# A change to a kernel

A Trainium2 kernel in raw Bass. Each change is traced through the code before it is run; then its result is given, and at the end why.

## The inputs

From the reference program:

~~~python
D_MODEL = 1024
BATCH = 1
SEQ = 512
DEPTH = 1
MIX_WIDTH = D_MODEL
CONV_WIDTH = MIX_WIDTH // 2
CONV_GROUPS = 8
CONV_K = 3
MLSTM_HEADS = 4
MLSTM_V_DIM = (MIX_WIDTH - CONV_WIDTH) // MLSTM_HEADS
MLSTM_QK_DIM = MLSTM_V_DIM // 2
CHUNK = 128
D_FF = 2816
FFN_RESIDUAL_SCALE = 0.5
EPS = 1e-6
NEG_INF = -1e30
IN_SIZES = (CONV_WIDTH, CONV_WIDTH, CONV_WIDTH,
            MLSTM_HEADS * MLSTM_QK_DIM, MLSTM_HEADS * MLSTM_QK_DIM,
            MLSTM_HEADS * MLSTM_V_DIM, MLSTM_HEADS * MLSTM_V_DIM,
            2 * MLSTM_HEADS, 2 * MLSTM_HEADS)
W_IN_COLS = sum(IN_SIZES)
N_HEADS = 16
HEAD_DIM = D_MODEL // N_HEADS
D_ATTN = N_HEADS * HEAD_DIM
BLOCK_Q = 128
SB_SCALE = HEAD_DIM ** -0.5
POOL_WINDOWS = (2, 4, 8, 16)
N_POOL_GROUPS = len(POOL_WINDOWS)
D_POOL = D_MODEL
POOL_GROUP_DIM = D_POOL // N_POOL_GROUPS
SPLITS = (D_ATTN, D_ATTN, D_ATTN, D_ATTN, D_POOL, D_POOL, D_MODEL, D_MODEL)
IN_COLS = sum(SPLITS)
_drawn_inputs = setup_inputs
def setup_inputs(seed=0):
    out = dict(first_inputs(seed))
    for name, value in second_inputs(seed + 1).items():
        if name != "x":
            out[name + "_2"] = value
    return out
def setup_inputs(seed=0):
    import zlib
    import numpy as np
    out = dict(_drawn_inputs(seed))
    spreads = {}
    factors = {'conv_b': 4.475,
     'gate_i_bias': 8.0,
     'mlstm_norm': 3.189,
     'norm_ffn2_post': 3.614,
     'norm_gain_2': 8.0,
     'b_ada_2': 8.0,
     'pool_scale_2': 8.0}
    for name, (base, spread) in spreads.items():
        noise = np.random.default_rng([zlib.crc32(name.encode()), seed]).standard_normal(out[name].shape)
        drawn = base * np.exp(spread * noise) if base else spread * noise
        out[name] = __import__('jax').numpy.asarray(drawn.astype(out[name].dtype))
    for name, factor in factors.items():
        out[name] = (out[name] * factor).astype(out[name].dtype)
    return out
~~~

## The kernel

This version passes the check below. Parts that the changes do not touch are left out, as marked.

~~~python
import concourse.bass as bass
from concourse import mybir
from contextlib import ExitStack
fp32 = mybir.dt.float32
f32r = mybir.dt.float32r
bf16 = mybir.dt.bfloat16
ALU = mybir.AluOpType
ACT = mybir.ActivationFunctionType
P = 128
T = 512
TB = T // P
D = 1024
KD = D // P
FF = 2816
KF = FF // P
SLOT = 2048
# ... lines 17 to 22 stand in the diff
CONV = 512
QO, KO, VO, OO, GO = 3 * CONV, 3 * CONV + 256, 3 * CONV + 512, 3 * CONV + 1024, 3 * CONV + 1536
# ... lines 25 to 27 left out
NFI = 2 * FF // CB
NFO = KF // 2
S_F1I = 0
S_F1O = S_F1I + NFI
S_MIX = S_F1O + NFO
S_MO = S_MIX + 12
S_F2I = S_MO + 4
S_F2O = S_F2I + NFI
S_ATT = S_F2O + NFO
S_POOL = S_ATT + 2 * PAIRS
S_FIN = S_POOL + 9
S_OUT = S_FIN + 16
S_END = S_OUT + 4
# ... lines 41 to 57 left out
        self.engine, self.sem, self.base, self.n, self.i, self.per = engine, sem, 0, 0, None, 0
# ... lines 59 to 63 left out
    def link(self, instruction):
        self.n += 1
        at = self.base + self.n
        if self.i is not None:
            at = self.i * self.per + at
        instruction.then_inc(self.sem, 1)
        self.engine.wait_ge(self.sem, at)
def program(nc, a, out):
    with ExitStack() as ctx:
        keep = ctx
        def sb(name, shape, dt=fp32, where=None):
            return (where or keep).enter_context(nc.sbuf_tensor(name, shape, dt))
        def sem(name):
            return ctx.enter_context(nc.semaphore(name))
        xT = sb("xT", [P, KD, T])
        ah = sb("ah", [P, KD, T], f32r)
        al = sb("al", [P, KD, T], f32r)
        raw = [sb(f"raw{i}", [P, SLOT]) for i in range(2)]
        wh = [sb(f"wh{i}", [P, SLOT], f32r) for i in range(2)]
# ... lines 83 to 88 stand in the diff
        maskF = sb("maskF", [P, P])
        maskB = sb("maskB", [P, P])
        identb = sb("identb", [P, P], bf16)
        maskS = sb("maskS", [P, P], bf16)
        zero1 = sb("zero1", [P, 1])
        par_rows = sb("par_rows", [P, P])
        par = sb("par", [P, P])
# ... lines 96 to 98 left out
        mod = sb("mod", [P, 24])
        gmod = sb("gmod", [P, KD])
        cT = sb("cT", [P, TB, 64])
        invc = sb("invc", [P, 4, 16])
        h7 = sb("h7", [P, T])
# ... lines 104 to 109 stand in the diff
            ada = sb("ada", [P, 3 * D], where=phase)
        with ExitStack() as phase:
            xtok = sb("xtok", [P, TB, D], where=phase)
        with ExitStack() as phase:
            outS = sb("outS", [P, TB, D], where=phase)
        with ExitStack() as phase:
            E = sb("E", [P, 2, TB, T], where=phase)
            Sx = sb("Sx", [P, TB, T], where=phase)
            Mb = sb("Mb", [P, 4, T], where=phase)
            Nm = sb("Nm", [P, 4, T], where=phase)
            mrow = sb("mrow", [64, T], where=phase)
            erow = sb("erow", [64, T], where=phase)
# ... lines 122 to 124 left out
            kS = sb("kS", [P, T], where=phase)
            cgS = sb("cgS", [P, 2, T], where=phase)
            ux = sb("ux", [P, 2, T + 2], where=phase)
# ... lines 128 to 139 stand in the diff
            gah = sb("gah", [P, KD, T], f32r, where=phase)
            gal = sb("gal", [P, KD, T], f32r, where=phase)
            with ExitStack() as inner:
# ... lines 143 to 168 left out
        ps = ctx.enter_context(nc.psum_tensor("ps", [P, 8, T], fp32))
        raw_full = [sem(f"raw_full{i}") for i in range(2)]
        hi_done, lo_done = sem("hi_done"), sem("lo_done")
# ... lines 172 to 180 stand in the diff
        h7_done = sem("h7_done")
        sc_done, ada_in, ada_step, ada_mm, mod_done = sem("sc_done"), sem("ada_in"), sem("ada_step"), sem("ada_mm"), sem("mod_done")
        act_self, dve_self, pool_self = sem("act_self"), sem("dve_self"), sem("pool_self")
        gpad, gw_hi, gw_lo, gate_mm = sem("gpad"), sem("gw_hi"), sem("gw_lo"), sem("gate_mm")
        z_done, abs_done, ln_done, rows_done, erow_done = sem("z_done"), sem("abs_done"), sem("ln_done"), sem("rows_done"), sem("erow_done")
# ... lines 186 to 189 left out
        y_done = sem("y_done")
        att_init = sem("att_init")
        q_mm, sig_done, w_done, t_mm, thi_done, tlo_done = sem("q_mm"), sem("sig_done"), sem("w_done"), sem("t_mm"), sem("thi_done"), sem("tlo_done")
        v_mm, vhi_done, vlo_done, pv_mm, ga_done, gah_done, gal_done = sem("v_mm"), sem("vhi_done"), sem("vlo_done"), sem("pv_mm"), sem("ga_done"), sem("gah_done"), sem("gal_done")
        qe_done, ke_done, ve_done, sz_done, zs_done = sem("qe_done"), sem("ke_done"), sem("ve_done"), sem("sz_done"), sem("zs_done")
# ... lines 195 to 201 stand in the diff
        col, n_par = {}, 0
        for name, rows in vectors:
            col[name] = n_par
            n_par += rows
        def pcol(name, k):
            return par[:, col[name] + k:col[name] + k + 1]
# ... lines 208 to 224 left out
        def _(sp):
# ... lines 226 to 234 left out
            def ffn(base_in, w_in, base_out, w_out):
                with sp.Fori(0, NFI // 2) as i:
                    gate, up = sp.snap(i * CB), sp.snap(i * CB + FF)
                    sp.wait_ge(lo_done, i * 2 + max(base_in - 1, 0))
                    load(base_in, w_in[:, :, bass.ds(gate, CB)])
                    sp.wait_ge(lo_done, i * 2 + base_in)
                    load(base_in + 1, w_in[:, :, bass.ds(up, CB)])
                with sp.Fori(0, NFO // 2) as i:
                    chunk = [sp.snap(i * 4), sp.snap(i * 4 + 2)]
                    for j in range(2):
                        sp.wait_ge(lo_done, i * 2 + (base_out + j - 1))
                        load(base_out + j, w_out[:, bass.ds(chunk[j], 2), :])
                sp.wait_ge(lo_done, base_out + NFO - 2)
                load(base_out + NFO - 1, w_out[:, 2 * (NFO - 1):2 * NFO, :])
# ... lines 249 to 275 left out
            with sp.Fori(1, 5) as c:
                at = [sp.snap(c * CB + (c0 - CB)) for c0 in (6 * D, 0, 7 * D, 0)]
                for j, w in enumerate((WHI, WBA, WHI, WBB)):
                    sp.wait_ge(lo_done, c * 4 + (S_FIN + j - 5))
                    load(S_FIN + j, w[:, :, bass.ds(at[j], CB)])
# ... lines 281 to 290 stand in the diff
            landed[n] = landed.get(n - 2, 0) + 16 * (2 if n in double else 1)
        @block.gpsimd
        def _(pool):
            chain = Chain(pool, pool_self)
# ... lines 295 to 314 left out
            with pool.Fori(0, 3 * KD) as j:
# ... lines 316 to 321 left out
                chain.link(nc.gpsimd.tensor_tensor(ada_raw[:, 0:2, :], ada_raw[:, 0:2, :], ada_raw[:, 2:4, :], ALU.add))
                nc.gpsimd.tensor_tensor(ada[:, bass.ds(j * P, P)], ada_raw[:, 0, :], ada_raw[:, 1, :],
                                        ALU.add).then_inc(ada_step, 1)
# ... lines 325 to 331 stand in the diff
            nc.gpsimd.memset(gl[:].bitcast(fp32), 0.0).then_inc(gpad, 1)
            pool.wait_ge(slot_used, S_ATT)
# ... lines 334 to 345 left out
        for s in MSLOTS:
# ... lines 347 to 353 stand in the diff
        def _(act):
            chain = Chain(act, act_self)
            at = 0
            for name, rows in vectors:
                act.dma_start(par_rows[at:at + rows, :], flat(a[name]).rearrange("(r p) -> r p", p=P)).then_inc(par_in, 16)
# ... lines 359 to 366 left out
            def hi(n, i=0):
                step = landed[n] - landed[n - 2] if n >= 2 else 16
                act.wait_ge(raw_full[n % 2], i * step + landed[n])
# ... lines 370 to 414 stand in the diff
                        unit(j + 2, i)
# ... lines 416 to 434 stand in the diff
                act.wait_ge(wk_mm, work[0])
                source = ps[:, 4 + (work[0] - 1) % 2, :]
                nc.scalar.activation(target, source if view is None else view(source), ACT.Copy, scale=scale).then_inc(wk_free, 1)
            n_slot = 0
            for step in MIXER:
# ... lines 440 to 493 left out
                elif kind == "hn":
# ... lines 495 to 499 left out
                    nc.scalar.activation(tt[:, h, :], tt[:, h, :], ACT.Sqrt).then_inc(hsr_done, 1)
            act.wait_ge(slot_used, S_MO)
# ... lines 502 to 514 stand in the diff
                if kind == "Q":
# ... lines 516 to 521 left out
                elif kind == "V":
                    act.wait_ge(v_mm, r + 1)
                    act.wait_ge(pv_mm, r * 2)
                    bank = ps[:, 6, :].rearrange("p (b d) -> p b d", d=P)
# ... lines 526 to 606 left out
            for j in range(4):
                act.wait_ge(mg_done, j + 1)
# ... lines 609 to 674 stand in the diff
                        unit(j + 2, i)
# ... lines 676 to 694 stand in the diff
                last = nc.vector.tensor_tensor(gl[:, :, cols], gw[:, :, HEADS * q:HEADS * q + HEADS],
# ... lines 696 to 701 stand in the diff
                if kind == "slot":
# ... lines 703 to 719 left out
                    elif what == "bg":
                        dve.wait_ge(slot_used, S_MIX + n_slot)
# ... lines 722 to 728 stand in the diff
                elif kind == "rows":
                    dve.wait_ge(z_done, 1)
                    nc.vector.scalar_tensor_tensor(lrow, zrow, -1.0, zrow, ALU.mult, ALU.min).then_inc(abs_done, 1)
# ... lines 732 to 769 left out
                elif kind == "hn":
# ... lines 771 to 777 left out
                    nc.vector.tensor_tensor(yT[:, 4 + head, :], dt_[:], sgo[:, h, :], ALU.mult).then_inc(y_done, 1)
            for j in range(4):
# ... lines 780 to 792 stand in the diff
                if kind == "Q":
# ... lines 794 to 800 left out
                elif kind == "V":
                    dve.wait_ge(vhi_done, r + 1)
                    bank = ps[:, 6, :].rearrange("p (b d) -> p b d", d=P)
# ... lines 804 to 895 left out
            with dve.Fori(0, 4) as c:
                for j in range(4):
# ... lines 898 to 905 left out
                    elif j == 3:
# ... lines 907 to 910 left out
                        nc.vector.tensor_tensor(mg[:, bass.ds(c * 2, 2), :], m1[:], m2[:], ALU.add).then_inc(mg_done, 1)
            for j in range(4):
                dve.wait_ge(rhi_done, R_OUT + j + 1)
                nc.vector.tensor_tensor(al[:, 2 * j:2 * j + 2, :], mg[:, 2 * j:2 * j + 2, :], ah[:, 2 * j:2 * j + 2, :].bitcast(fp32),
# ... lines 915 to 928 stand in the diff
                nc.tensor.matmul(bank, w[0], m[0], start=start, stop=False)
                nc.tensor.matmul(bank, w[0], m[1], start=False, stop=False)
# ... lines 931 to 945 stand in the diff
                pe.wait_ge(rlo_done, ready)
                for kk in range(2):
                    for c in blocks:
                        if kk == 0 and before:
                            before(c)
                        at = slice(kk * D + c * P, kk * D + (c + 1) * P)
# ... lines 952 to 1001 stand in the diff
                if work[0] > 2:
                    pe.wait_ge(wk_free, work[0] - 2)
                return ps[:, 4 + (work[0] - 1) % 2, :]
            n_slot = 0
            for step in MIXER:
                kind = step[0]
# ... lines 1008 to 1023 stand in the diff
                    for b in range(TB):
                        last = nc.tensor.transpose(bank[:, b * 64:(b + 1) * 64], crow[:, b * P:(b + 1) * P], ident[0:64, 0:64])
# ... lines 1026 to 1046 left out
                elif kind == "mm":
# ... lines 1048 to 1052 left out
                    order = range(TB) if d == 0 else range(TB - 1, -1, -1)
# ... lines 1054 to 1058 left out
                elif kind == "hn":
                    p, h = step[1:]
                    pe.wait_ge(hsq_done, 2 * p + h + 1)
# ... lines 1062 to 1074 stand in the diff
                    i = step[2]
                    idx, n = 4 * h + i, (i + 1) * P
# ... lines 1077 to 1080 left out
                    bank, d = ps[:, 4 + idx % 2, :], slice(DK * h, DK * h + DK)
# ... lines 1082 to 1109 left out
                def steps(k):
                    for step in ATT_STEPS.get(8 * j + k, []):
                        att_step(step, r)
# ... lines 1113 to 1145 left out
            with pe.Fori(0, 4) as c:
                for j, moving in enumerate(((ah, al), (gah, gal), (ah, al), (dh, dl))):
# ... lines 1148 to 1154 left out
                    if j == 3:
# ... lines 1156 to 1171 stand in the diff
    from concourse import mybir as m
# ... lines 1173 to 1182 left out
~~~

## The check

Each version is built for the chip and then run in the instruction-level simulator with its race detector on. The run must end, and the outputs must be finite and agree with the reference within bounds. A version can fail by a data race, a semaphore race, a deadlock, NaN or inf, wrong values, a read of memory that it has not written, or a refusal by the build. The simulator fills memory that was never written with NaN and refuses most reads of bytes that still belong to an earlier tile.

## Change 1, to the kernel above

~~~diff
--- before.py
+++ after.py
@@ -17,6 +17,7 @@
 CB = SLOT // KD
 EPS = 1e-6
 NEG = -1e30
+ORDER = [7, 4, 0, 1, 2, 3, 5, 6]
 HEADS = 4
 DK = 64
 DV = 128
@@ -83,6 +84,9 @@
         wl = [sb(f"wl{i}", [P, SLOT], f32r) for i in range(2)]
         sq = sb("sq", [P, 2, T])
         rstd = sb("rstd", [P, T])
+        r4 = sb("r4", [P, TB])
+        diag = sb("diag", [P, TB, P])
+        scrap = sb("scrap", [P, 4])
         tt = sb("tt", [P, 2, T])
         ident = sb("ident", [P, P])
         ones = sb("ones", [P, P])
@@ -104,6 +108,7 @@
         with ExitStack() as phase:
             hid = sb("hid", [P, KF, T], where=phase)
             sg = sb("sg", [P, 2, T], where=phase)
+            gt = sb("gt", [P, 2, T], where=phase)
             rh = sb("rh", [P, 2, 2, T], f32r, where=phase)
             rl = sb("rl", [P, 2, 2, T], f32r, where=phase)
             ada_raw = sb("ada_raw", [P, KD, P], where=phase)
@@ -128,12 +133,11 @@
             ct = sb("ct", [P, 2, T], where=phase)
             sgo = sb("sgo", [P, 2, T], where=phase)
             hs = sb("hs", [P, 2, T], where=phase)
-            dg = sb("dg", [P, TB, P], where=phase)
             with ExitStack() as inner:
                 gh = sb("gh", [P, KD, P], f32r, where=inner)
                 gl = sb("gl", [P, KD, P], f32r, where=inner)
             yT = sb("yT", [P, KD, T], where=phase)
-        dt_ = h7
+        dt_, dg = h7, diag
         zrow, lrow = E[:, 0, 0, :], E[:, 0, 1, :]
         frow, brow, crow = E[0:64, 0, 2, :], E[0:64, 0, 3, :], E[0:64, 1, 0, :]
         with ExitStack() as phase:
@@ -172,9 +176,12 @@
         slot_used = sem("slot_used")
         x_in, par_in = sem("x_in"), sem("par_in")
         const_done, par_cols, par_ready = sem("const_done"), sem("par_cols"), sem("par_ready")
-        xt_mm, xt_free = sem("xt_mm"), sem("xt_free")
+        xt_mm = sem("xt_mm")
         x_ready = sem("x_ready")
         sq_done, sum_acc, var_done, rstd_done = sem("sq_done"), sem("sum_acc"), sem("var_done"), sem("rstd_done")
+        diag_done, rb_done = sem("diag_done"), sem("rb_done")
+        bank_done = sem("bank_done")
+        gt_done, ut_done = sem("gt_done"), sem("ut_done")
         t_done, ah_done, a_ready = sem("t_done"), sem("ah_done"), sem("a_ready")
         silu_done, hid_ready = sem("silu_done"), sem("hid_ready")
         rhi_done, rlo_done = sem("rhi_done"), sem("rlo_done")
@@ -195,7 +202,7 @@
         u_in, zsig, zb_done, d_done, dhi_done, dlo_done = sem("u_in"), sem("zsig"), sem("zb_done"), sem("d_done"), sem("dhi_done"), sem("dlo_done")
         pw_mm, yb_t, ybh_done, ybl_done = sem("pw_mm"), sem("yb_t"), sem("ybh_done"), sem("ybl_done")
         sm_done, m_done, mg_done = sem("sm_done"), sem("m_done"), sem("mg_done")
-        ot_mm, ot_done, out_done = sem("ot_mm"), sem("ot_done"), sem("out_done")
+        ot_mm, ota_done, otv_done, out_done = sem("ot_mm"), sem("ota_done"), sem("otv_done"), sem("out_done")
         vectors = [("norm_ffn1_pre", 8), ("norm_ffn1_post", 8), ("norm_mix_pre", 8), ("norm_mix_post", 8),
                    ("norm_ffn2_pre", 8), ("norm_ffn2_post", 8), ("norm_gain_2", 8), ("final_gain_2", 8),
                    ("c_2", 8), ("b_ada_2", 24), ("pool_scale_2", 8), ("conv_w", 12), ("conv_b", 4), ("mlstm_norm", 4)]
@@ -281,10 +288,13 @@
             for j in range(4):
                 sp.wait_ge(lo_done, S_OUT + j - 1)
                 load(S_OUT + j, WHO[:, 2 * j:2 * j + 2, :])
-            sp.wait_ge(ot_done, KD)
-            for b in range(TB):
-                sp.dma_start(out[0, b * P:(b + 1) * P, :], outS[:, b, :]).then_inc(out_done, 16)
-            sp.wait_ge(out_done, 16 * TB)
+            view = out.rearrange("o (b p) c -> p (o b) c", p=P)
+            half = slice(0, D // 2), slice(D // 2, D)
+            sp.wait_ge(ota_done, 3)
+            sp.wait_ge(otv_done, 5)
+            for c in half:
+                sp.dma_start(view[:, :, c], outS[:, :, c]).then_inc(out_done, 16)
+            sp.wait_ge(out_done, 16 * 2)
         double = {S_MIX + j for j, s in enumerate(MSLOTS) if s[2] == "qk"} | set(range(S_ATT, S_POOL + 2))
         landed = {}
         for n in range(S_END):
@@ -325,7 +335,6 @@
                 pool.wait_ge(ada_step, j + 1)
             chain.leave(3 * KD)
             pool.wait_ge(slot_used, S_MIX)
-            pool.wait_ge(ada_mm, 1)
             nc.gpsimd.memset(gh[:].bitcast(fp32), 0.0)
             nc.gpsimd.memset(ux[:, :, 0:1], 0.0)
             nc.gpsimd.memset(ux[:, :, T + 1:T + 2], 0.0)
@@ -347,7 +356,11 @@
             tally[s[2] in DVE_EVAC] += 1
             evacuated.append((pf_dve if s[2] in DVE_EVAC else pf_act, tally[s[2] in DVE_EVAC]))
         R_F1, R_MO, R_F2, R_OUT = 0, NFO, NFO + 4, 2 * NFO + 4
-        LAST = [7, 0, 1, 2, 3, 4, 5, 6]
+        def whole(o, last, j):
+            return (bank_done, 7 * o + j + 1) if j < 7 else (slot_used, last + 1)
+        T_OF = {1: 0, 2: 1, 3: 2, 5: 3, 6: 4, 7: 5}
+        OUT_ORDER = ORDER[1:] + ORDER[:1]
+        OUT_ACT, OUT_DVE = [1, 4, 7], [0, 2, 3, 5, 6]
         def span(direction, b):
             return (b * P, T) if direction == 0 else (0, (b + 1) * P)
         @block.scalar
@@ -370,45 +383,59 @@
                 if n >= 2:
                     act.wait_ge(slot_used, i * 2 + (n - 1))
                 nc.scalar.activation(wh[n % 2][:], raw[n % 2][:], ACT.Copy).then_inc(hi_done, 1)
-            def squares(stage, ready, order=range(KD), banks=False):
-                for j, k in enumerate(order):
+            def squares(stage, ready, banks=False):
+                for j, k in enumerate(ORDER):
                     ready(j, k)
                     if 8 * stage + j >= 2:
                         act.wait_ge(sum_acc, 8 * stage + j - 1)
                     source = xT[:, k, :] if not banks else ps[:, k, :] if k < 7 else h7[:]
                     nc.scalar.activation(sq[:, j % 2, :], source, ACT.Square).then_inc(sq_done, 1)
+            def root(stage):
                 act.wait_ge(var_done, stage + 1)
-                nc.scalar.activation(rstd[:], rstd[:], ACT.Sqrt).then_inc(rstd_done, 1)
+                nc.scalar.activation(r4[:], r4[:], ACT.Sqrt).then_inc(rstd_done, 1)
+            def load_root(n):
+                nc.scalar.activation(scrap[:, n:n + 1], zero1[:], ACT.Sqrt)
             def pre_norm(stage, pre, x_stage, shift=False):
                 squares(stage, lambda j, k: act.wait_ge(x_ready, 8 * x_stage + j + 1))
-                for k in range(KD):
-                    act.wait_ge(t_done, 8 * stage + k + 1)
+                root(stage)
+                for j, k in enumerate(ORDER):
+                    act.wait_ge(t_done, 8 * T_OF[stage] + j + 1)
                     if shift:
-                        nc.scalar.activation(ah[:, k, :], tt[:, k % 2, :], ACT.Identity, bias=mod[:, k:k + 1]).then_inc(ah_done, 1)
+                        nc.scalar.activation(ah[:, k, :], tt[:, j % 2, :], ACT.Identity, bias=mod[:, k:k + 1]).then_inc(ah_done, 1)
                     else:
-                        nc.scalar.activation(ah[:, k, :], tt[:, k % 2, :], ACT.Copy).then_inc(ah_done, 1)
-            def post_norm(stage, last):
+                        nc.scalar.activation(ah[:, k, :], tt[:, j % 2, :], ACT.Copy).then_inc(ah_done, 1)
+            def scaled_hi(pre, x_stage, gain):
+                for j, k in enumerate(ORDER):
+                    act.wait_ge(x_ready, 8 * x_stage + j + 1)
+                    nc.scalar.activation(ah[:, k, :], xT[:, k, :], ACT.Copy, scale=pcol(gain, k)).then_inc(ah_done, 1)
+            def post_norm(stage, o, last):
+                load_root(o)
                 def ready(j, k):
-                    if j == 0:
-                        act.wait_ge(slot_used, last + 1)
                     if k == 7:
-                        act.wait_ge(h7_done, (stage + 1) // 2)
+                        act.wait_ge(h7_done, o + 1)
+                    else:
+                        act.wait_ge(*whole(o, last, j))
                 squares(stage, ready, banks=True)
-            def out_hi(first, j, source, target, ready):
-                ready()
-                nc.scalar.activation(target, source, ACT.Copy).then_inc(rhi_done, 1)
-            def ffn(f, base_in, base_out):
-                with act.Fori(0, NFI // 2) as i:
-                    hi(base_in + 2, i)
-                    act.wait_ge(hid_ready, i + f * NFO)
-                    nc.scalar.activation(sg[:], ps[:, 0:2, :], ACT.Silu).then_inc(silu_done, 1)
-                    hi(base_in + 3, i)
+                root(stage)
+            def ffn(f, stage, base_in, base_out):
                 def unit(j, i=0):
                     act.wait_ge(hid_ready, i * 2 + (f * NFO + j + 1))
-                    act.wait_ge(slot_used, i * 2 + (base_out + j - 1))
+                    if j >= 2:
+                        act.wait_ge(slot_used, i * 2 + (base_out + j - 1))
                     nc.scalar.activation(rh[:, j % 2, :, :], hid[:, bass.ds(i * 4 + 2 * j, 2), :], ACT.Copy).then_inc(rhi_done, 1)
-                unit(0)
-                unit(1)
+                def pair(i, units=()):
+                    hi(base_in + 2, i)
+                    if isinstance(i, int) and i == 0:
+                        root(stage)
+                    for j in units:
+                        unit(j)
+                    act.wait_ge(gt_done, i + (f * NFO + 1))
+                    nc.scalar.activation(sg[:], gt[:], ACT.Silu).then_inc(silu_done, 1)
+                    hi(base_in + 3, i)
+                pair(0)
+                with act.Fori(1, NFO - 1) as i:
+                    pair(i)
+                pair(NFO - 1, (0, 1))
                 with act.Fori(0, 4) as i:
                     for j in range(2):
                         hi(base_out + j + 2, i)
@@ -416,19 +443,22 @@
                 hi(base_out + 10)
                 unit(10)
                 hi(base_out + 11)
-                hi(base_out + 12)
             hi(0)
+            act.wait_ge(par_ready, 1)
+            scaled_hi(0, 0, "norm_ffn1_pre")
             hi(1)
-            act.wait_ge(par_ready, 1)
+            squares(0, lambda j, k: None)
             nc.scalar.activation(sc[:], par[:, col["c_2"]:col["c_2"] + KD], ACT.Silu).then_inc(sc_done, 1)
-            pre_norm(0, 0, 0)
-            ffn(0, S_F1I, S_F1O)
-            post_norm(1, S_MIX - 1)
+            act.wait_ge(const_done, 1)
+            load_root(3)
+            ffn(0, 0, S_F1I, S_F1O)
+            post_norm(1, 0, S_MIX - 1)
             act.wait_ge(gpad, 1)
             for q in range(4):
                 instruction = nc.scalar.activation(gh[:, :, 32 * q:32 * q + HEADS], gw[:, :, HEADS * q:HEADS * q + HEADS], ACT.Copy)
             instruction.then_inc(gw_hi, 1)
             pre_norm(2, 1, 1)
+            hi(S_MIX + 1)
             work = [0]
             def from_work(target, view=None, scale=1.0):
                 work[0] += 1
@@ -502,13 +532,16 @@
             for j in range(4):
                 act.wait_ge(pf_dve if j < 2 else y_done, 2 * (j + 1) if j < 2 else 2 * (j - 1))
                 nc.scalar.activation(ah[:, 2 * j:2 * j + 2, :], yT[:, 2 * j:2 * j + 2, :], ACT.Copy).then_inc(rhi_done, 1)
-            for j in range(4):
+            for j in range(3):
                 hi(S_MO + j + 2)
-            post_norm(3, S_F2I - 1)
-            pre_norm(4, 2, 2)
-            ffn(1, S_F2I, S_F2O)
-            post_norm(5, S_ATT - 1)
+            post_norm(3, 1, S_F2I - 1)
+            scaled_hi(2, 2, "norm_ffn2_pre")
+            hi(S_F2I + 1)
+            squares(4, lambda j, k: None)
+            ffn(1, 4, S_F2I, S_F2O)
+            post_norm(5, 2, S_ATT - 1)
             pre_norm(6, 3, 3, shift=True)
+            hi(S_ATT + 1)
             act.wait_ge(att_init, 1)
             def att_step(step, r):
                 kind, h = step[0], step[1] if len(step) > 1 else 0
@@ -609,66 +642,101 @@
                 nc.scalar.activation(ah[:, 2 * j:2 * j + 2, :], mg[:, 2 * j:2 * j + 2, :], ACT.Copy).then_inc(rhi_done, 1)
             for j in range(2):
                 hi(S_OUT + j + 2)
-            squares(7, lambda j, k: act.wait_ge(x_ready, 8 * 4 + j + 1), order=LAST)
-            for k in range(KD):
-                act.wait_ge(ot_mm, k + 1)
-                nc.scalar.activation(outS[:, :, k * P:(k + 1) * P], ps[:, 4 + k % 2, :].rearrange("p (b d) -> p b d", d=P),
-                                     ACT.Copy).then_inc(ot_done, 1)
+            load_root(3)
+            squares(7, lambda j, k: act.wait_ge(x_ready, 8 * 4 + j + 1))
+            root(7)
+            for n in OUT_ACT:
+                act.wait_ge(ot_mm, n + 1)
+                k = OUT_ORDER[n]
+                for b in range(TB):
+                    last = nc.scalar.activation(outS[:, b, k * P:(k + 1) * P], ps[:, k, b * P:(b + 1) * P], ACT.Copy, scale=r4[:, b:b + 1])
+                last.then_inc(ota_done, 1)
         @block.vector
         def _(dve):
             chain = Chain(dve, dve_self)
             def lo(n, i=0):
                 dve.wait_ge(hi_done, i * 2 + (n + 1))
                 nc.vector.tensor_tensor(wl[n % 2][:], raw[n % 2][:], wh[n % 2][:].bitcast(fp32), ALU.subtract).then_inc(lo_done, 1)
-            def variance(stage):
+            def variance(stage, bank, spread=True):
                 dve.wait_ge(sum_acc, 8 * stage + 8)
-                chain.link(nc.vector.tensor_scalar(rstd[:], ps[:, 7, :], 1.0 / D, EPS, ALU.mult, ALU.add))
-                nc.vector.reciprocal(rstd[:], rstd[:]).then_inc(var_done, 1)
+                chain.link(nc.vector.tensor_scalar(r4[:], ps[:, bank, 0:TB], 1.0 / D, EPS, ALU.mult, ALU.add))
+                nc.vector.reciprocal(r4[:], r4[:]).then_inc(var_done, 1)
                 dve.wait_ge(rstd_done, stage + 1)
+                if spread:
+                    nc.vector.tensor_tensor(diag[:], ident[:].unsqueeze(1).to_broadcast([P, TB, P]),
+                                            r4[:].unsqueeze(2).to_broadcast([P, TB, P]), ALU.mult).then_inc(diag_done, 1)
+                    dve.wait_ge(rb_done, stage + 1)
             def pre_norm(stage, pre, gain, shift=False):
-                variance(stage)
-                def scaled(k):
-                    if k >= 2:
-                        dve.wait_ge(a_ready, 8 * pre + k - 1)
-                    nc.vector.scalar_tensor_tensor(tt[:, k % 2, :], xT[:, k, :], gain(k), rstd[:], ALU.mult, ALU.mult).then_inc(t_done, 1)
+                variance(stage, 4)
+                def scaled(j):
+                    if j >= 2:
+                        dve.wait_ge(a_ready, 8 * pre + j - 1)
+                    k = ORDER[j]
+                    nc.vector.scalar_tensor_tensor(tt[:, j % 2, :], xT[:, k, :], gain(k), ps[:, 4, :], ALU.mult, ALU.mult).then_inc(t_done, 1)
                 scaled(0)
-                for k in range(KD):
-                    if k + 1 < KD:
-                        scaled(k + 1)
-                    dve.wait_ge(ah_done, 8 * pre + k + 1)
+                for j, k in enumerate(ORDER):
+                    if j + 1 < KD:
+                        scaled(j + 1)
+                    dve.wait_ge(ah_done, 8 * pre + j + 1)
                     if shift:
-                        nc.vector.scalar_tensor_tensor(al[:, k, :], tt[:, k % 2, :], mod[:, k:k + 1], ah[:, k, :].bitcast(fp32),
+                        nc.vector.scalar_tensor_tensor(al[:, k, :], tt[:, j % 2, :], mod[:, k:k + 1], ah[:, k, :].bitcast(fp32),
                                                        ALU.add, ALU.subtract).then_inc(a_ready, 1)
                     else:
-                        nc.vector.tensor_tensor(al[:, k, :], tt[:, k % 2, :], ah[:, k, :].bitcast(fp32), ALU.subtract).then_inc(a_ready, 1)
-            def post_norm(stage, last, gain, factor, x_stage):
-                dve.wait_ge(slot_used, last + 1)
+                        nc.vector.tensor_tensor(al[:, k, :], tt[:, j % 2, :], ah[:, k, :].bitcast(fp32), ALU.subtract).then_inc(a_ready, 1)
+            def scaled_lo(j, pre, gain):
+                k = ORDER[j]
+                dve.wait_ge(ah_done, 8 * pre + j + 1)
+                nc.vector.scalar_tensor_tensor(al[:, k, :], xT[:, k, :], pcol(gain, k), ah[:, k, :].bitcast(fp32),
+                                               ALU.mult, ALU.subtract).then_inc(a_ready, 1)
+            def post_norm(stage, o, last, gain, factor, x_stage, after=None):
+                dve.wait_ge(*whole(o, last, 0))
                 nc.vector.tensor_copy(h7[:], ps[:, 7, :]).then_inc(h7_done, 1)
-                variance(stage)
-                def scaled(k):
-                    if k >= 2:
-                        dve.wait_ge(x_ready, 8 * x_stage + k - 1)
-                    nc.vector.scalar_tensor_tensor(tt[:, k % 2, :], ps[:, k, :] if k < 7 else h7[:], pcol(gain, k), rstd[:],
+                variance(stage, 7)
+                chain.link(nc.vector.tensor_copy(rstd[:], ps[:, 7, :]))
+                def scaled(j):
+                    if j >= 2:
+                        dve.wait_ge(x_ready, 8 * x_stage + j - 1)
+                    k = ORDER[j]
+                    dve.wait_ge(*whole(o, last, j))
+                    nc.vector.scalar_tensor_tensor(tt[:, j % 2, :], ps[:, k, :] if k < 7 else h7[:], pcol(gain, k), rstd[:],
                                                    ALU.mult, ALU.mult).then_inc(t_done, 1)
                 scaled(0)
-                for k in range(KD):
-                    if k + 1 < KD:
-                        scaled(k + 1)
-                    dve.wait_ge(t_done, 8 * stage + k + 1)
-                    nc.vector.scalar_tensor_tensor(xT[:, k, :], tt[:, k % 2, :], factor, xT[:, k, :], ALU.mult, ALU.add).then_inc(x_ready, 1)
-            def ffn(f, base_in, base_out):
-                with dve.Fori(0, NFI // 2) as i:
-                    lo(base_in + 2, i)
-                    lo(base_in + 3, i)
-                    dve.wait_ge(silu_done, i + (f * NFO + 1))
-                    dve.wait_ge(slot_used, i * 2 + (base_in + 2))
-                    nc.vector.tensor_tensor(hid[:, bass.ds(i * 2, 2), :], sg[:], ps[:, 2:4, :], ALU.mult).then_inc(hid_ready, 1)
+                for j, k in enumerate(ORDER):
+                    if j + 1 < KD:
+                        scaled(j + 1)
+                    dve.wait_ge(t_done, 8 * T_OF[stage] + j + 1)
+                    nc.vector.scalar_tensor_tensor(xT[:, k, :], tt[:, j % 2, :], factor, xT[:, k, :], ALU.mult, ALU.add).then_inc(x_ready, 1)
+                    if after and j:
+                        after(j - 1)
+                if after:
+                    after(KD - 1)
+            def ffn(f, stage, base_in, base_out):
+                r2 = rstd[:].unsqueeze(1).to_broadcast([P, 2, T])
                 def unit(j, i=0):
                     dve.wait_ge(rhi_done, i * 2 + ((R_F1, R_F2)[f] + j + 1))
                     nc.vector.tensor_tensor(rl[:, j % 2, :, :], hid[:, bass.ds(i * 4 + 2 * j, 2), :],
                                             rh[:, j % 2, :, :].bitcast(fp32), ALU.subtract).then_inc(rlo_done, 1)
-                unit(0)
-                unit(1)
+                def pair(i, units=()):
+                    lo(base_in + 2, i)
+                    if isinstance(i, int) and i == 0:
+                        variance(stage, 4)
+                        chain.link(nc.vector.tensor_copy(rstd[:], ps[:, 4, :]))
+                    else:
+                        dve.wait_ge(hid_ready, i + f * NFO)
+                    dve.wait_ge(slot_used, i * 2 + (base_in + 1))
+                    nc.vector.tensor_tensor(gt[:], ps[:, 0:2, :], r2, ALU.mult).then_inc(gt_done, 1)
+                    for j in units:
+                        unit(j)
+                    dve.wait_ge(silu_done, i + (f * NFO + 1))
+                    dve.wait_ge(slot_used, i * 2 + (base_in + 2))
+                    nc.vector.tensor_tensor(gt[:], sg[:], ps[:, 2:4, :], ALU.mult).then_inc(ut_done, 1)
+                    dve.wait_ge(ut_done, i + (f * NFO + 1))
+                    nc.vector.tensor_tensor(hid[:, bass.ds(i * 2, 2), :], gt[:], r2, ALU.mult).then_inc(hid_ready, 1)
+                    lo(base_in + 3, i)
+                pair(0)
+                with dve.Fori(1, NFO - 1) as i:
+                    pair(i)
+                pair(NFO - 1, (0, 1))
                 with dve.Fori(0, 4) as i:
                     for j in range(2):
                         lo(base_out + j + 2, i)
@@ -676,19 +744,19 @@
                 lo(base_out + 10)
                 unit(10)
                 lo(base_out + 11)
-                lo(base_out + 12)
             nc.vector.memset(gbias[:], 0.0).then_inc(par_cols, 1)
-            dve.wait_ge(xt_mm, 1)
+            for j, k in enumerate(ORDER):
+                dve.wait_ge(xt_mm, j + 1)
+                nc.vector.tensor_copy(xT[:, k, :], ps[:, j % 4, :]).then_inc(x_ready, 1)
+            dve.wait_ge(xt_mm, KD + 1)
             nc.vector.tensor_copy(par[:, 0:n_par], ps[:, 7, 0:n_par]).then_inc(par_ready, 1)
-            for k in range(KD):
-                dve.wait_ge(xt_mm, k + 2)
-                nc.vector.tensor_copy(xT[:, k, :], ps[:, k % 4, :]).then_inc(x_ready, 1)
             lo(0)
+            dve.wait_ge(par_ready, 1)
+            for j in range(KD):
+                scaled_lo(j, 0, "norm_ffn1_pre")
             lo(1)
-            dve.wait_ge(par_ready, 1)
-            pre_norm(0, 0, lambda k: pcol("norm_ffn1_pre", k))
-            ffn(0, S_F1I, S_F1O)
-            post_norm(1, S_MIX - 1, "norm_ffn1_post", 0.5, 1)
+            ffn(0, 0, S_F1I, S_F1O)
+            post_norm(1, 0, S_MIX - 1, "norm_ffn1_post", 0.5, 1)
             dve.wait_ge(gw_hi, 1)
             for q in range(4):
                 cols = slice(32 * q, 32 * q + HEADS)
@@ -696,6 +764,7 @@
                                                gh[:, :, cols].bitcast(fp32), ALU.subtract)
             last.then_inc(gw_lo, 1)
             pre_norm(2, 1, lambda k: pcol("norm_mix_pre", k))
+            lo(S_MIX + 1)
             n_slot = 0
             for step in MIXER:
                 kind = step[0]
@@ -722,7 +791,7 @@
                         nc.vector.tensor_tensor(yT[:, 2 * p:2 * p + 2, :], ct[:], ps[:, b:b + 2, :], ALU.mult).then_inc(pf_dve, 1)
                 elif kind == "gates":
                     dve.wait_ge(ada_mm, 1)
-                    nc.vector.tensor_tensor(mod[:], ps[:, 0, 0:24], par[:, col["b_ada_2"]:col["b_ada_2"] + 24], ALU.add).then_inc(mod_done, 1)
+                    nc.vector.tensor_tensor(mod[:], ps[:, 7, 0:24], par[:, col["b_ada_2"]:col["b_ada_2"] + 24], ALU.add).then_inc(mod_done, 1)
                     dve.wait_ge(mod_done, 1)
                     chain.link(nc.vector.tensor_scalar(gmod[:], mod[:, 8:16], 1.0, None, ALU.add))
                     chain.link(nc.vector.tensor_tensor(gmod[:], gmod[:], par[:, col["norm_gain_2"]:col["norm_gain_2"] + 8], ALU.mult))
@@ -780,13 +849,14 @@
                 dve.wait_ge(rhi_done, R_MO + j + 1)
                 nc.vector.tensor_tensor(al[:, 2 * j:2 * j + 2, :], yT[:, 2 * j:2 * j + 2, :], ah[:, 2 * j:2 * j + 2, :].bitcast(fp32),
                                         ALU.subtract).then_inc(rlo_done, 1)
-            for j in range(4):
+            for j in range(3):
                 lo(S_MO + j + 2)
-            post_norm(3, S_F2I - 1, "norm_mix_post", 1.0, 2)
-            pre_norm(4, 2, lambda k: pcol("norm_ffn2_pre", k))
-            ffn(1, S_F2I, S_F2O)
-            post_norm(5, S_ATT - 1, "norm_ffn2_post", 0.5, 3)
+            post_norm(3, 1, S_F2I - 1, "norm_mix_post", 1.0, 2, after=lambda j: scaled_lo(j, 2, "norm_ffn2_pre"))
+            lo(S_F2I + 1)
+            ffn(1, 4, S_F2I, S_F2O)
+            post_norm(5, 2, S_ATT - 1, "norm_ffn2_post", 0.5, 3)
             pre_norm(6, 3, lambda k: gmod[:, k:k + 1], shift=True)
+            lo(S_ATT + 1)
             dve.wait_ge(att_init, 1)
             def att_step(step, r):
                 kind, h = step[0], step[1] if len(step) > 1 else 0
@@ -915,14 +985,25 @@
                                         ALU.subtract).then_inc(rlo_done, 1)
             for j in range(2):
                 lo(S_OUT + j + 2)
-            dve.wait_ge(slot_used, S_END)
-            for k in LAST:
+            def gained(j):
+                k = ORDER[j]
+                dve.wait_ge(x_ready, 8 * 4 + j + 1)
+                if j >= 3:
+                    dve.wait_ge(ot_mm, j - 2)
+                target = h7[:] if k == 7 else tt[:, j % 2, :]
+                nc.vector.tensor_scalar(target, xT[:, k, :], pcol("final_gain_2", k), None, ALU.mult).then_inc(t_done, 1)
+            for j, k in enumerate(ORDER):
+                dve.wait_ge(*whole(3, S_END - 1, j))
                 nc.vector.scalar_tensor_tensor(xT[:, k, :], ps[:, k, :], mod[:, 16 + k:17 + k], xT[:, k, :], ALU.mult, ALU.add).then_inc(x_ready, 1)
-            variance(7)
-            for k in range(KD):
-                if k >= 2:
-                    dve.wait_ge(ot_mm, k - 1)
-                nc.vector.scalar_tensor_tensor(tt[:, k % 2, :], xT[:, k, :], pcol("final_gain_2", k), rstd[:], ALU.mult, ALU.mult).then_inc(t_done, 1)
+                if j:
+                    gained(j - 1)
+            gained(KD - 1)
+            variance(7, 7, spread=False)
+            for n in OUT_DVE:
+                dve.wait_ge(ot_mm, n + 1)
+                k = OUT_ORDER[n]
+                nc.vector.tensor_tensor(outS[:, :, k * P:(k + 1) * P], ps[:, k, :].rearrange("p (b d) -> p b d", d=P),
+                                        r4[:].unsqueeze(2).to_broadcast([P, TB, P]), ALU.mult).then_inc(otv_done, 1)
         @block.tensor
         def _(pe):
             def three(bank, w, m, start, stop):
@@ -931,15 +1012,15 @@
                 return nc.tensor.matmul(bank, w[1], m[0], start=False, stop=stop)
             def in_slot(n, i, banks, moving, steps=None, ready=None, each=2):
                 pe.wait_ge(lo_done, i * each + (n + 1))
-                for k in range(KD):
+                for j, k in enumerate(ORDER):
                     if steps:
-                        steps(k)
+                        steps(j)
                     if ready is not None:
-                        pe.wait_ge(a_ready, 8 * ready + k + 1)
+                        pe.wait_ge(a_ready, 8 * ready + j + 1)
                     for c in range(2):
                         at = slice(k * CB + c * P, k * CB + (c + 1) * P)
                         last = three(ps[:, banks + c, :], (wh[n % 2][:, at], wl[n % 2][:, at]),
-                                     (moving[0][:, k, :], moving[1][:, k, :]), k == 0, k == KD - 1)
+                                     (moving[0][:, k, :], moving[1][:, k, :]), j == 0, j == KD - 1)
                 last.then_inc(slot_used, 1)
             def out_slot(n, i, moving, ready, first=False, last=False, blocks=range(KD), before=None):
                 pe.wait_ge(lo_done, i * 2 + (n + 1))
@@ -952,50 +1033,80 @@
                         end = three(ps[:, c, :], (wh[n % 2][:, at], wl[n % 2][:, at]), (moving[0][:, kk, :], moving[1][:, kk, :]),
                                     first and kk == 0, last and kk == 1)
                 end.then_inc(slot_used, 1)
-            def sums(stage, before=None):
+            def last_slot(n, moving, ready, o, stage, before=None, whole_bank=None):
+                pe.wait_ge(lo_done, n + 1)
+                pe.wait_ge(rlo_done, ready)
+                for j, c in enumerate(ORDER):
+                    for kk in range(2):
+                        at = slice(kk * D + c * P, kk * D + (c + 1) * P)
+                        end = three(ps[:, c, :], (wh[n % 2][:, at], wl[n % 2][:, at]), (moving[0][:, kk, :], moving[1][:, kk, :]),
+                                    False, kk == 1)
+                    end.then_inc(bank_done if j < 7 else slot_used, 1)
+                    if j >= 2:
+                        if j == 2:
+                            before()
+                        sum_of(stage, 7, j - 2)
+                        if whole_bank:
+                            whole_bank(j - 2)
+                for j in (6, 7):
+                    sum_of(stage, 7, j)
+                    if whole_bank:
+                        whole_bank(j)
+            def sum_of(stage, bank, j):
+                pe.wait_ge(sq_done, 8 * stage + j + 1)
+                for b in range(TB):
+                    last = nc.tensor.matmul(ps[:, bank, b:b + 1], sq[:, j % 2, b * P:(b + 1) * P], ones[:, 0:1],
+                                            start=j == 0 and b == 0, stop=j == KD - 1 and b == TB - 1)
+                last.then_inc(sum_acc, 1)
+            def sums(stage, bank):
                 for j in range(KD):
-                    pe.wait_ge(sq_done, 8 * stage + j + 1)
-                    if j == 0 and before:
-                        before()
-                    nc.tensor.matmul(ps[:, 7, :], ones[:], sq[:, j % 2, :], start=j == 0, stop=j == KD - 1).then_inc(sum_acc, 1)
-            def ffn(f, pre, base_in, base_out):
-                with pe.Fori(0, NFI // 2) as i:
-                    pe.wait_ge(silu_done, i + f * NFO)
-                    in_slot(base_in, i, 0, (ah, al), ready=pre)
-                    pe.wait_ge(hid_ready, i + f * NFO)
-                    in_slot(base_in + 1, i, 2, (ah, al))
+                    sum_of(stage, bank, j)
+            def spread(stage, bank):
+                pe.wait_ge(diag_done, stage + 1)
+                nc.tensor.matmul(ps[:, bank, :], ones[:], diag[:].rearrange("p b t -> p (b t)"), start=True, stop=True).then_inc(rb_done, 1)
+            def ffn(f, pre, stage, base_in, base_out, o):
+                def pair(i):
+                    first = isinstance(i, int) and i == 0
+                    if f or not first:
+                        pe.wait_ge(gt_done, i + f * NFO)
+                    in_slot(base_in, i, 0, (ah, al), ready=pre if first else None)
+                    if first:
+                        sums(stage, 4)
+                    if f or not first:
+                        pe.wait_ge(ut_done, i + f * NFO)
+                    in_slot(base_in + 1, i, 2, (ah, al), steps=(lambda j: spread(stage, 4) if j == 3 else None) if first else None)
+                pair(0)
+                with pe.Fori(1, NFO) as i:
+                    pair(i)
                 def unit(j, i=0, **more):
                     out_slot(base_out + j, i, (rh[:, j % 2, :, :], rl[:, j % 2, :, :]), i * 2 + ((R_F1, R_F2)[f] + j + 1), **more)
                 def free(c):
                     if c == 0:
-                        pe.wait_ge(silu_done, (f + 1) * NFO)
+                        pe.wait_ge(gt_done, (f + 1) * NFO)
                     if c == 2:
-                        pe.wait_ge(hid_ready, (f + 1) * NFO)
+                        pe.wait_ge(ut_done, (f + 1) * NFO)
                 unit(0, first=True, blocks=[4, 5, 6, 7, 0, 1, 2, 3], before=free)
                 with pe.Fori(0, 4) as i:
                     unit(1, i)
                     unit(2, i)
                 unit(9)
-                unit(10, last=True)
+                last_slot(base_out + 10, (rh[:, 0, :, :], rl[:, 0, :, :]), (R_F1, R_F2)[f] + 11, o, stage + 1,
+                          lambda: pe.wait_ge(h7_done, o + 1))
+                spread(stage + 1, 7)
             pe.wait_ge(const_done, 1)
+            pe.wait_ge(x_in, 16 * TB)
+            for j, k in enumerate(ORDER):
+                if j >= 4:
+                    pe.wait_ge(x_ready, j - 3)
+                for b in range(TB):
+                    last = nc.tensor.transpose(ps[:, j % 4, b * P:(b + 1) * P], xtok[:, b, k * P:(k + 1) * P], ident[:])
+                last.then_inc(xt_mm, 1)
             pe.wait_ge(par_in, 16 * (len(vectors) + 5))
             nc.tensor.transpose(ps[:, 7, 0:n_par], par_rows[0:n_par, :], ident[0:n_par, 0:n_par]).then_inc(xt_mm, 1)
-            pe.wait_ge(x_in, 16 * TB)
-            for k in range(KD):
-                if k >= 4:
-                    pe.wait_ge(x_ready, k - 3)
-                for b in range(TB):
-                    last = nc.tensor.transpose(ps[:, k % 4, b * P:(b + 1) * P], xtok[:, b, k * P:(k + 1) * P], ident[:])
-                last.then_inc(xt_mm, 1)
-            sums(0, lambda: pe.wait_ge(par_ready, 1))
-            ffn(0, 0, S_F1I, S_F1O)
-            sums(1, lambda: pe.wait_ge(h7_done, 1))
-            pe.wait_ge(ada_step, 3 * KD)
-            pe.wait_ge(t_done, 8 * 1 + 1)
-            for j in range(3 * KD):
-                last = nc.tensor.matmul(ps[:, 0, j:j + 1], ada[:, j * P:(j + 1) * P], ones[:, 0:1], start=True, stop=True)
-            last.then_inc(ada_mm, 1)
-            sums(2)
+            ffn(0, 0, 0, S_F1I, S_F1O, 0)
+            pe.wait_ge(t_done, 8 * T_OF[1] + 2)
+            sums(2, 4)
+            spread(2, 4)
             work = [0]
             def use_work():
                 work[0] += 1
@@ -1008,16 +1119,18 @@
                 if kind == "slot":
                     if n_slot >= 2:
                         pe.wait_ge(*evacuated[n_slot - 2])
-                    elif n_slot == 0:
-                        pe.wait_ge(mod_done, 1)
                     in_slot(S_MIX + n_slot, 0, 2 * (n_slot % 2), (ah, al))
                     n_slot += 1
                 elif kind == "gates":
                     pe.wait_ge(gw_lo, 1)
-                    for k in range(KD):
-                        pe.wait_ge(a_ready, 8 * 1 + k + 1)
-                        last = three(ps[:, 6, :], (gh[:, k, :], gl[:, k, :]), (ah[:, k, :], al[:, k, :]), k == 0, k == KD - 1)
+                    for j, k in enumerate(ORDER):
+                        pe.wait_ge(a_ready, 8 * 1 + j + 1)
+                        last = three(ps[:, 6, :], (gh[:, k, :], gl[:, k, :]), (ah[:, k, :], al[:, k, :]), j == 0, j == KD - 1)
                     last.then_inc(gate_mm, 1)
+                    pe.wait_ge(ada_step, 3 * KD)
+                    for j in range(3 * KD):
+                        last = nc.tensor.matmul(ps[:, 7, j:j + 1], ada[:, j * P:(j + 1) * P], ones[:, 0:1], start=True, stop=True)
+                    last.then_inc(ada_mm, 1)
                 elif kind == "cols":
                     pe.wait_ge(rows_done, 1)
                     bank = use_work()
@@ -1062,13 +1175,14 @@
                     nc.tensor.matmul(use_work(), ones[:], sq[:, h, :], start=True, stop=True).then_inc(wk_mm, 1)
             pe.wait_ge(pf_dve, 4)
             pe.wait_ge(y_done, 4)
-            for j in range(4):
-                out_slot(S_MO + j, 0, (ah[:, 2 * j:2 * j + 2, :], al[:, 2 * j:2 * j + 2, :]), R_MO + j + 1, first=j == 0, last=j == 3)
-            sums(3, lambda: pe.wait_ge(h7_done, 2))
-            sums(4)
-            ffn(1, 2, S_F2I, S_F2O)
-            sums(5, lambda: pe.wait_ge(h7_done, 3))
-            sums(6)
+            for j in range(3):
+                out_slot(S_MO + j, 0, (ah[:, 2 * j:2 * j + 2, :], al[:, 2 * j:2 * j + 2, :]), R_MO + j + 1, first=j == 0)
+            last_slot(S_F2I - 1, (ah[:, 6:8, :], al[:, 6:8, :]), R_MO + 4, 1, 3, lambda: pe.wait_ge(h7_done, 2))
+            spread(3, 7)
+            ffn(1, 2, 4, S_F2I, S_F2O, 2)
+            pe.wait_ge(t_done, 8 * T_OF[5] + 2)
+            sums(6, 4)
+            spread(6, 4)
             def att_step(step, r):
                 kind, h = step[0], step[1] if len(step) > 1 else 0
                 if kind == "Q":
@@ -1156,16 +1270,18 @@
                         pe.wait_ge(ybl_done, 4)
                     in_slot(S_FIN + j, c, 2 * (j % 2), moving, each=4)
             pe.wait_ge(m_done, 8)
-            for j in range(4):
-                out_slot(S_OUT + j, 0, (ah[:, 2 * j:2 * j + 2, :], al[:, 2 * j:2 * j + 2, :]), R_OUT + j + 1, first=j == 0, last=j == 3)
-            sums(7)
-            for k in range(KD):
-                pe.wait_ge(t_done, 8 * 7 + k + 1)
-                if k >= 2:
-                    pe.wait_ge(ot_done, k - 1)
+            for j in range(3):
+                out_slot(S_OUT + j, 0, (ah[:, 2 * j:2 * j + 2, :], al[:, 2 * j:2 * j + 2, :]), R_OUT + j + 1, first=j == 0)
+            def turn(j):
+                k = ORDER[j]
+                pe.wait_ge(t_done, 8 * T_OF[7] + j + 1)
                 for b in range(TB):
-                    last = nc.tensor.transpose(ps[:, 4 + k % 2, b * P:(b + 1) * P], tt[:, k % 2, b * P:(b + 1) * P], ident[:])
+                    source = h7[:, b * P:(b + 1) * P] if k == 7 else tt[:, j % 2, b * P:(b + 1) * P]
+                    last = nc.tensor.transpose(ps[:, k, b * P:(b + 1) * P], source, ident[:])
                 last.then_inc(ot_mm, 1)
+            last_slot(S_END - 1, (ah[:, 6:8, :], al[:, 6:8, :]), R_OUT + 4, 3, 7, lambda: None, lambda j: turn(j) if j else None)
+            pe.wait_ge(var_done, 8)
+            turn(0)
 def kernel(**inputs):
     import numpy as np
     import concourse.bacc as bacc
~~~

### Trace

**Step 1. Hunks.**
- `ORDER = [7, 4, 0, 1, 2, 3, 5, 6]`; new tiles `r4`, `diag`, `scrap`, `gt`; `dg` becomes an alias of `diag`.
- Semaphores: `xt_free` and `ot_done` leave; `diag_done`, `rb_done`, `bank_done`, `gt_done`, `ut_done`, `ota_done`, `otv_done` arrive.
- SP: output in two DMAs after `ota_done` 3 and `otv_done` 5.
- Pool: the `ada_mm` wait before clearing `gh` goes.
- Helpers: `whole`, `T_OF`, the output orders.
- ACT: `squares`, `root`, `scaled_hi`, `post_norm` and `ffn` are rewritten.
- DVE: `variance` works on `r4` and spreads through PSUM; `scaled_lo`, `post_norm(after=)`, `ffn` with `gt`; new tail; `mod` is read from bank 7.
- PE: `in_slot` follows ORDER; `last_slot`, `sum_of`, `spread` are added; ada matmuls move to bank 7; `turn` transposes the output.

**Step 2. Are the sums legal and correct?** `sum_of` uses a [128,128] slice of `sq` as the stationary operand and `ones[:, 0:1]` as the moving one, giving [128,1] in column b. Only j=0, b=0 has `start`. The Trainium skill's PSUM page says this clears written-bits over the whole bank, so columns 1 to 3 overwrite on their first trip and add afterwards. Column b holds the sums of tokens b*128 onward. `spread` multiplies `ones` by the diagonals and broadcasts `r4` along all partitions. The arithmetic is right.

**Step 3. Start-up and the first FFN.** Transposes use banks `j % 4`, and trip 4 waits `x_ready` 1. `in_slot(base_in, 0, 0, ...)` writes banks 0 and 1 after `a_ready` 1. DVE issues `scaled_lo(0)` behind all eight xT copies, so those banks are read. `sums(0, 4)` uses bank 4, untouched so far. `spread` at j == 3 of the second slot waits for `diag_done`. DVE reaches it after `lo(base_in + 2)`, which needs `slot_used` for the first slot, already posted. No cycle forms. `r4` and `rstd` are written before their reads.

**Step 4. FFN pairs.** At pair 0, `gt_done` becomes 1, `silu_done` 1, `ut_done` 1, `hid_ready` 1. PE pair 1 waits `gt_done` 1 before rewriting banks 0 and 1 and `ut_done` 1 before banks 2 and 3. DVE waits `hid_ready` i before rewriting `gt`. At pair 10, PE waits 10 on each. DVE's `gt` precedes units 0 and 1, and ACT's units precede the silu, so they pair up. The output pass waits 11 in `free`. All ordered.

**Step 5. `last_slot` and `post_norm(1)`.** Bank 7 finishes first and posts `bank_done` 1; DVE copies it to `h7`; PE's `before()` waits for `h7_done` before `sum_of` writes bank 7. `whole(0, last, j)` asks 1 to 7, then `slot_used`. For o = 1 it asks 8 to 14. Counts agree. Before `sums(2, 4)` PE waits `t_done` 2, so DVE's read of bank 4 (ORDER[1]) is done; ACT's read precedes `sum_acc` 16, which that `t_done` already requires. That edge is explicit.

**Step 6. Does `post_norm(3)` into `ffn(1)` have the same edges?** Here the normalisation overlaps the next FFN through `after=lambda j: scaled_lo(j, 2, "norm_ffn2_pre")`. DVE issues:
- `scaled(0)` reads `h7`.
- j=0: `scaled(1)` reads bank 4; xT block 7 is updated.
- j=1: `scaled(2)` reads bank 0; xT block 4 is updated; `after(0)` runs and posts `a_ready`.
- j=2: `scaled(3)` reads bank 1; update; `after(1)`.

`a_ready` stood at 16 (8 from the first FFN, 8 from `pre_norm(2, 1)`), so `after(0)` makes it 17.

PE after `spread(3, 7)` enters `pair(0)`. It waits `gt_done` 11, met since the first FFN. Then `in_slot(S_F2I, 0, 0, (ah, al), ready=2)` waits `lo_done` for S_F2I. That slot is S_MO + 4, posted by `lo(S_MO + j + 2)` at j=2, before `post_norm(3)`. At j=0 it waits `pe.wait_ge(a_ready, 8 * ready + j + 1)`, which is 17. Then both `c` run with `start` set: `ps[:, 0, :]`, then `ps[:, 1, :]`.

Bank 0 was read by `scaled(2)`, ahead of `after(0)` on the FIFO queue. Bank 1 is read by `scaled(3)`, issued behind the increment that releases PE.

**Step 7. Does another wait order bank 1?** `spread(3, 7)` waits `diag_done` 4, posted before any `scaled`. `a_ready` 18, which does follow `scaled(3)`, is waited for only at j=1, after bank 1 is first written. The second chain, `ah_done` 17, needs only `x_ready` 17. The read by `scaled(3)` posts `t_done` 20 (8 * 2 + 4), and PE has no `t_done` wait between `last_slot` and this `in_slot`; the one with `T_OF[5]` comes after `ffn(1)`. ACT's square of bank 1 is covered, since `diag_done` follows `sum_acc` 32. Thus DVE's read and PE's write of bank 1 are unordered. The PSUM page adds that two engines in one bank and quadrant at once is a collision, so this is a hazard beyond stale values. PE does three matmuls into bank 0 first, so on a kind schedule the values could survive; no semaphore makes it so.

**Step 8. Banks 2 and 3, and 4.** The second slot of that pair starts after the first slot has waited `a_ready` 24, beyond every `scaled`. `sums(4, 4)` is covered likewise. Only bank 1 is exposed.

**Step 9. The tail.** `gained(3)` rewrites `tt[:, 1]` after `ot_mm` 1, posted by `turn(1)`; `gained(0)` goes to `h7`. `turn(j)` waits `t_done` 40 + j + 1, after bank k was read. `sum_of(7, 7, 0)` waits `sq_done` 57, which follows DVE's read of bank 7 through `x_ready`. `turn(0)` waits `var_done` 8, after bank 7's sums are read. OUT_ACT has three posts and OUT_DVE five, matching SP.

**Step 10. Other places.** Use of bank 7 elsewhere in the mixer lies in left-out lines, so the ada move there is not settled. The SBUF total cannot be formed; `diag` largely replaces `dg`, and `gt` adds 4 KiB to one phase.

**Step 11. Weighing.** No build fault, deadlock or value error was found on printed lines. The unordered pair on bank 1 (`scaled(3)` against the first `in_slot` of the second FFN) exists on every schedule, so the race detector should report it. The forecast is a data race.

Verdict before the run: it fails with a data race (chance of passing: 6 in 100).

### Result

The version read memory that it had not written, or went out of bounds.

~~~text
RuntimeError: Attempt to read data for sbuf tensor ada (id: 44) accessed memory that's potentially conflicting with
  - gh (line 76, 
~~~

## Trying a fix

The message, cut after `gh (line 76, `, says that a read of `ada` meets bytes now held by `gh`. The two tiles come from different phases. Change 1 moved the 24 `ada` matmuls behind the gate matmuls, which themselves read `gh`, and dropped Pool's `ada_mm` wait. So `gh` must be filled before `ada` is read. Restoring the wait alone would deadlock: Pool's `gpad` holds back ACT's `gw_hi`, hence `gw_lo` and PE. The matmuls move ahead of the gates and the wait returns. After `t_done` 2, `rstd` has been copied from bank 7, so that bank can still serve. Two more missing orders are mended: step 7's bank 1, where `scaled(3)` posts `t_done` 20, and ACT's tail, which reads `r4` as `scale` without waiting for its own `Sqrt`, `rstd_done` 8.

~~~diff
--- before.py
+++ after.py
@@ -336,4 +336,5 @@
             chain.leave(3 * KD)
             pool.wait_ge(slot_used, S_MIX)
+            pool.wait_ge(ada_mm, 1)
             nc.gpsimd.memset(gh[:].bitcast(fp32), 0.0)
             nc.gpsimd.memset(ux[:, :, 0:1], 0.0)
@@ -646,4 +647,5 @@
             squares(7, lambda j, k: act.wait_ge(x_ready, 8 * 4 + j + 1))
             root(7)
+            act.wait_ge(rstd_done, 8)
             for n in OUT_ACT:
                 act.wait_ge(ot_mm, n + 1)
@@ -1105,5 +1107,9 @@
             nc.tensor.transpose(ps[:, 7, 0:n_par], par_rows[0:n_par, :], ident[0:n_par, 0:n_par]).then_inc(xt_mm, 1)
             ffn(0, 0, 0, S_F1I, S_F1O, 0)
+            pe.wait_ge(ada_step, 3 * KD)
             pe.wait_ge(t_done, 8 * T_OF[1] + 2)
+            for j in range(3 * KD):
+                last = nc.tensor.matmul(ps[:, 7, j:j + 1], ada[:, j * P:(j + 1) * P], ones[:, 0:1], start=True, stop=True)
+            last.then_inc(ada_mm, 1)
             sums(2, 4)
             spread(2, 4)
@@ -1128,8 +1134,4 @@
                         last = three(ps[:, 6, :], (gh[:, k, :], gl[:, k, :]), (ah[:, k, :], al[:, k, :]), j == 0, j == KD - 1)
                     last.then_inc(gate_mm, 1)
-                    pe.wait_ge(ada_step, 3 * KD)
-                    for j in range(3 * KD):
-                        last = nc.tensor.matmul(ps[:, 7, j:j + 1], ada[:, j * P:(j + 1) * P], ones[:, 0:1], start=True, stop=True)
-                    last.then_inc(ada_mm, 1)
                 elif kind == "cols":
                     pe.wait_ge(rows_done, 1)
@@ -1180,4 +1182,5 @@
             last_slot(S_F2I - 1, (ah[:, 6:8, :], al[:, 6:8, :]), R_MO + 4, 1, 3, lambda: pe.wait_ge(h7_done, 2))
             spread(3, 7)
+            pe.wait_ge(t_done, 8 * T_OF[3] + 4)
             ffn(1, 2, 4, S_F2I, S_F2O, 2)
             pe.wait_ge(t_done, 8 * T_OF[5] + 2)
~~~

PE reads `ada` before Pool may clear `gh`, and its two waits need neither `gpad` nor the gates, so no cycle forms. DVE still reads `mod` from bank 7 behind `ada_mm`. The waits for `t_done` 20 and `rstd_done` 8 count increments that are posted without their waiters. The open risk is the left-out mixer and attention code: its use of bank 7 and of `diag` through `dg` cannot be checked, and a further missing order may show. Chance of passing: 72 in 100.

The patched version passed the check.

The run confirms that the three mends together pass; none was tested alone, and the patched version was not run on a chip. The patch cures the fault: `ada` is again read before `gh` is cleared. It gives up the `ada` matmuls' place behind the gates, but keeps bank 7 and the dropped `mod_done` wait. The wait for `t_done` 20 also holds back the first bank 0 matmuls, which do not need it; only the matmuls into bank 1 do.

## Why change 1 failed

The deciding rule is in the code: a buffer's bytes may be reused only after its last read. Before the change, `pool.wait_ge(ada_mm, 1)` placed the Pool memset behind the matmuls that read `ada`, and PE issued those before the gates. A chip's results would be harmed, since part of `mod` would be computed from gate weights and zeros instead of `ada` (not run).

The trace in hindsight. Step 1 noted "the `ada_mm` wait before clearing `gh` goes", but no later step visited it. Step 10 took up only bank 7 of the moved matmuls; it never asked which bytes that wait guarded. The removed wait and the PE order, gates first and `ada` second, showed that `gh` is filled before `ada` is read. That the two tiles share bytes comes from the message, since allocations ahead of `gh` are among the left-out lines.

Step 7's race on bank 1 matches the printed semaphores but comes later, in the second FFN. The run stopped before it, so Step 11's forecast of a data race named the wrong first failure. The patched version waits there for `t_done` `8 * T_OF[3] + 4`; no run showed the race itself.

Step 9 missed that ACT writes `r4` in `root(7)` and reads it as `scale=r4[:, b:b + 1]` with only `ot_mm` between, which does not follow that write. The Trainium skill's VectorE page reports a ScalarE accumulator output read stale as the next `scale`. The patched version adds `act.wait_ge(rstd_done, 8)`, which no run tested alone.

To carry over. When a change removes a wait or moves the reads that it waited for, find the bytes that the wait guarded, from the SBUF offsets of every phase that may share them. Then check that each later write to those bytes is still ordered after the last read of the old tile.
